# A change to a kernel

A Trainium2 kernel in Tile. Each change is traced through the code before it is run; then its result is given, and at the end why.

## The inputs

From the reference program:

~~~python
D_MODEL = 1024
BATCH = 1
SEQ = 256
DEPTH = 2
GRID_W = 64
CTX_LEN = 256
HEAD_DIM = 64
RET_HEADS = 4
RET_DK = 64
RET_DV = 128
RET_CHUNK = 128
NA_HEADS = 8
NA_ROWS = 8
NA_COLS = 16
GQA_Q_HEADS = 8
GQA_KV_HEADS = 2
GQA_GROUP = GQA_Q_HEADS // GQA_KV_HEADS
Q_BLOCK = 128
D_FF = 4 * D_MODEL
ROPE_BASE = 10000.0
NORM_EPS = 1e-6
NEG_INF = -1e30
RET_QK_W = RET_HEADS * RET_DK
RET_V_W = RET_HEADS * RET_DV
NA_W = NA_HEADS * HEAD_DIM
GQA_Q_W = GQA_Q_HEADS * HEAD_DIM
GQA_KV_W = GQA_KV_HEADS * HEAD_DIM
SPLIT_SIZES = (RET_QK_W, RET_QK_W, RET_V_W, RET_V_W, NA_W, NA_W, NA_W,
               GQA_Q_W, GQA_KV_W, GQA_KV_W, D_MODEL, D_MODEL, D_MODEL)
SPLIT_POINTS = tuple(int(v) for v in np.cumsum(SPLIT_SIZES)[:-1])
IN_W = int(sum(SPLIT_SIZES))
kernel_name = "hybrid_retention_natten_gqa_dit_block"
_drawn_inputs = setup_inputs
def setup_inputs(seed: int = 0) -> dict:
    key = jax.random.key(seed)
    ks = jax.random.split(key, 24)
    f32 = jnp.float32
    d = D_MODEL
    def nrm(k, shape, scale):
        return jax.random.normal(k, shape, f32) * scale
    decay_base = jnp.log(2.0 ** (5.0 + jnp.arange(RET_HEADS, dtype=f32)) - 1.0)
    return {
        "x": nrm(ks[0], (BATCH, SEQ, d), 1.0),
        "c": nrm(ks[1], (BATCH, d), 1.0),
        "ctx": nrm(ks[2], (BATCH, CTX_LEN, d), 1.0),
        "c_ctx": nrm(ks[3], (d,), 1.0),
        "w_mod": nrm(ks[4], (DEPTH, d, 6 * d), 0.5 * d ** -0.5),
        "b_mod": nrm(ks[5], (DEPTH, 6 * d), 0.02),
        "g_pre_mix": 1.0 + nrm(ks[6], (DEPTH, d), 0.1),
        "g_post_mix": 1.0 + nrm(ks[7], (DEPTH, d), 0.1),
        "g_pre_mlp": 1.0 + nrm(ks[8], (DEPTH, d), 0.1),
        "g_post_mlp": 1.0 + nrm(ks[9], (DEPTH, d), 0.1),
        "w_in": nrm(ks[10], (DEPTH, d, IN_W), d ** -0.5),
        "ret_decay_logit": decay_base + nrm(ks[11], (DEPTH, 2, RET_HEADS), 0.1),
        "na_rel_bias": nrm(ks[12], (DEPTH, NA_HEADS, 2 * NA_ROWS - 1, 2 * NA_COLS - 1), 0.1),
        "gqa_q_norm": 1.0 + nrm(ks[13], (DEPTH, HEAD_DIM), 0.1),
        "gqa_k_norm": 1.0 + nrm(ks[14], (DEPTH, HEAD_DIM), 0.1),
        "w_br_ret": nrm(ks[15], (DEPTH, RET_V_W, d), RET_V_W ** -0.5),
        "w_br_na": nrm(ks[16], (DEPTH, NA_W, d), NA_W ** -0.5),
        "w_br_gqa": nrm(ks[17], (DEPTH, GQA_Q_W, d), GQA_Q_W ** -0.5),
        "w_out": nrm(ks[18], (DEPTH, d, d), d ** -0.5),
        "w_mlp_in": nrm(ks[19], (DEPTH, d, D_FF), d ** -0.5),
        "w_mlp_out": nrm(ks[20], (DEPTH, D_FF, d), D_FF ** -0.5),
    }
def setup_inputs(seed=0):
    import zlib
    import numpy as np
    out = dict(_drawn_inputs(seed))
    spreads = {}
    factors = {'na_rel_bias': 8.0, 'gqa_q_norm': 8.0, 'gqa_k_norm': 8.0}
    for name, (base, spread) in spreads.items():
        noise = np.random.default_rng([zlib.crc32(name.encode()), seed]).standard_normal(out[name].shape)
        drawn = base * np.exp(spread * noise) if base else spread * noise
        out[name] = __import__('jax').numpy.asarray(drawn.astype(out[name].dtype))
    for name, factor in factors.items():
        out[name] = (out[name] * factor).astype(out[name].dtype)
    return out
~~~

## The kernel

This version passes the check below. Parts that the changes do not touch are left out, as marked.

~~~python
from contextlib import ExitStack
import numpy as np
import concourse.bass as bass
import concourse.tile as tile
from concourse import mybir
from concourse._compat import with_exitstack
F32 = mybir.dt.float32
F32R = mybir.dt.float32r
I32 = mybir.dt.int32
AF = mybir.ActivationFunctionType
ALU = mybir.AluOpType
AX = mybir.AxisListType
PSUM = bass.MemoryType.PSUM
D = 1024
KC = 8
IN_W = 6912
DFF = 4096
EPS = 1e-6
RQ, RK, RV, RG, NQ, NK, NV, GQ, GK, GA, GB, GC = (
    0, 256, 512, 1024, 1536, 2048, 2560, 3072, 3584, 3840, 4864, 5888)
MANUAL = False
NS = 31
M0A = -28
M0B = -2
MLA = 16
# ... lines 26 to 32 stand in the diff
WSP = 2
NSPL = 7
PB1 = 1
TAIL2 = True
SWAP = (0, 1)
PEO = ((99, 99), (99, 99))
HLD = 2
GAPF = 0
MPE = False
M1A, M1B = 8, 40
# ... lines 43 to 55 stand in the diff
        self.tc, self.engine, self.own = tc, engine, False
    def __getattr__(self, name):
        call = getattr(self.engine, name)
        def go(*a, **k):
            ins = call(*a, **k)
            if Ordered.on or self.own:
                self.tc.keep_in_program_order(ins)
            return ins
        return go
@with_exitstack
def kernel_body(
    ctx: ExitStack,
    tc: tile.TileContext,
    x: bass.AP,
    xc: bass.AP,
    ccol: bass.AP,
    w_mod: bass.AP,
    b_mod: bass.AP,
# ... lines 74 to 77 left out
    relb: bass.AP,
# ... lines 79 to 90 left out
):
    nc = tc.nc
    v_, s_, t_ = Ordered(tc, nc.vector), Ordered(tc, nc.scalar), Ordered(tc, nc.tensor)
    const = ctx.enter_context(tc.tile_pool(name="const", bufs=1))
# ... lines 95 to 98 left out
    wrp = ctx.enter_context(tc.tile_pool(name="wrp", bufs=WR))
    whp = ctx.enter_context(tc.tile_pool(name="whp", bufs=WH))
    wlp = ctx.enter_context(tc.tile_pool(name="wlp", bufs=WH))
# ... lines 102 to 104 left out
    st = {}
    def S(name, dt=F32R):
        return sp.tile([128, 2, 512], dt, tag="s", name=name)
    def HL(name, n=512):
        if n == 512:
            t = S(name)
            return t[:, 0, :], t[:, 1, :]
        t = st.pop(("half", name), None)
        o = 512
        if t is None:
            t = st["half", name] = S(name)
# ... lines 116 to 118 left out
    def T(name, w=512):
        return tp.tile([128, w], F32, tag="t", name=name)
# ... lines 121 to 124 left out
    def att(name="pa"):
        return atp.tile([128, 512], F32, tag="at", name=name)
    def f(ap):
        return ap.bitcast(F32)
    def ts(o, i, s1, s2, o0, o1):
        v_.tensor_scalar(out=o, in0=i, scalar1=s1, scalar2=s2, op0=o0, op1=o1)
    def tt(o, a, b, op):
        return v_.tensor_tensor(out=o, in0=a, in1=b, op=op)
    def stt(o, a, s, b, o0, o1):
        v_.scalar_tensor_tensor(out=o, in0=a, scalar=s, in1=b, op0=o0, op1=o1)
    def split(src, hi, lo, scale=None):
        if scale is None:
            s_.copy(hi, src)
            tt(lo, src, f(hi), ALU.subtract)
        else:
            s_.activation(hi, src, AF.Copy, scale=scale)
            stt(lo, src, scale, f(hi), ALU.mult, ALU.subtract)
    def rsqrt(y, v, a):
        ts(y.bitcast(I32), v.bitcast(I32), -0.5, 1597463007.0, ALU.mult, ALU.add)
        for _ in range(3):
            stt(a, y, -0.5, v, ALU.mult, ALU.mult)
            tt(a, a, y, ALU.mult)
            stt(y, a, 1.5, y, ALU.add, ALU.mult)
    def mm3(ps, a, b, first, last):
        (ah, al), (bh, bl) = a, b
        t_.matmul(ps, ah, bh, start=first, stop=False)
        t_.matmul(ps, ah, bl, start=False, stop=False)
        t_.matmul(ps, al, bh, start=False, stop=last)
    def mm3_pair(outs, keeps, moves):
        for p, (i, j) in enumerate(((0, 0), (0, 1), (1, 0))):
            for o, a, b in zip(outs, keeps, moves):
                t_.matmul(o, a[i], b[j], start=(p == 0), stop=(p == 2))
    ident = const.tile([128, 128], F32, tag="ident", name="ident")
    cosT = const.tile([128, 256], F32, tag="cosT", name="cosT")
    sinT = const.tile([128, 256], F32, tag="sinT", name="sinT")
    rel = const.tile([128, 2, 256], F32, tag="rel", name="rel")
    sel = const.tile([128, 20], F32, tag="sel", name="sel")
# ... lines 162 to 167 stand in the diff
    onesf = const.tile([128, 128], F32, tag="onesf", name="onesf")
    gp = const.tile([128, 4, 8], F32, tag="gp", name="gp")
    gq_gain = const.tile([128, 4], F32, tag="gain", name="gain")
    lgt = const.tile([128, 16], F32, tag="lgt", name="lgt")
    lgn = const.tile([128, 16], F32, tag="lgn", name="lgn")
    lg256 = const.tile([128, 16], F32, tag="lg256", name="lg256")
    queue = []
    loaded = [0]
    pending = []
    def wload(spec):
        ap, k, n, raw_only = spec
        raw = wrp.tile([128, 1024], F32, tag="wr", name="wr")
        nc.sync.dma_start(out=raw.rearrange("p (k n) -> p k n", k=k), in_=ap)
        return raw
    def wsplit(spec, raw):
        ap, k, n, raw_only = spec
        if raw_only:
            return (raw.rearrange("p (k n) -> p k n", k=k),)
        hi = whp.tile([128, 1024], F32R, tag="wh", name="wh")
        lo = wlp.tile([128, 1024], F32R, tag="wl", name="wl")
        s_.copy(hi, raw)
        tt(lo, raw, f(hi), ALU.subtract)
        return (hi.rearrange("p (k n) -> p k n", k=k), lo.rearrange("p (k n) -> p k n", k=k))
    def wspec(w, r0, nk, c0, n, raw_only=False):
        return (w[r0:r0 + 128 * nk, c0:c0 + n].rearrange("(k p) n -> p k n", p=128), nk, n, raw_only)
# ... lines 193 to 262 stand in the diff
                    w = slice(128 * i, 128 * i + 128)
                    mm3(pr[i], (w_[0][:, k, w], w_[1][:, k, w]), hpair(kc, 512), kc == 0, kc == 7)
# ... lines 265 to 304 stand in the diff
        return [([], go)]
    def mod_pe(l, vec):
        name = ("sh1", "sc1", "gt1", "sh2", "sc2", "gt2")[vec]
        def fin(half, ps):
            r = T("r1")
            s_.copy(r[0:1, :], ps[0:1, :])
            gb = T("gb")
            nc.gpsimd.dma_start(
                out=gb, in_=gpost[l, vec // 3, half * 512:half * 512 + 512].partition_broadcast(128))
            bb = T("bb")
            nc.gpsimd.dma_start(
                out=bb, in_=b_mod[l, vec * D + half * 512:vec * D + half * 512 + 512].partition_broadcast(128))
            if half == 0:
                st[l, name, 0] = S("G0", F32)
            pg = att("pg")
            t_.matmul(pg, onesf[0:1, :], r[0:1, :], start=True, stop=True)
            tt(bb, pg, bb, ALU.add)
            tt(st[l, name, 0][:, half, :], bb, gb, ALU.mult)
        def step(half, q):
            def go(ws):
                if q == 0:
                    st["modps"] = mmt("modps")
                ps = st["modps"]
                for k in range(2):
                    kc = 2 * q + k
                    t_.matmul(ps[0:2, :], cs[:, kc, :], ws[0][:, k, :], start=(kc == 0), stop=(kc == 7))
                if q == 3:
                    fin(half, ps)
            return go
        return [([wspec(w_mod[l], 256 * q, 2, vec * D + half * 512, 512, True)], step(half, q))
                for half in range(2) for q in range(4)]
    def mod_dve(l, vec, streams):
        name = ("sh1", "sc1", "gt1", "sh2", "sc2", "gt2")[vec]
        gate = vec in (2, 5)
        M = {}
        def fin1():
            for s in streams:
                a = st.pop(("acc", s))
                M[s] = [S("ahi"), S("alo")]
                split(a, *M[s])
        def fin2():
            if gate:
                for s in streams:
                    G = S(f"G{s}", F32)
                    st[l, name, s] = G
                    for half in range(2):
                        if s == streams[0]:
                            gb = T("gb")
                            st["gb", half] = gb
                            nc.gpsimd.dma_start(
                                out=gb, in_=gpost[l, vec // 3, half * 512:half * 512 + 512].partition_broadcast(128))
                        pg = att("pg")
                        t_.matmul(pg, ones, M[s][0][:, half, :], start=True, stop=False)
                        t_.matmul(pg, ones, M[s][1][:, half, :], start=False, stop=True)
                        tt(G[:, half, :], pg, st["gb", half], ALU.mult)
                return
            ns = len(streams)
            M["r"] = []
            for half in range(2):
                ps = att("pmr")
                for s in streams:
                    for p in range(2):
                        t_.matmul(ps, oneh[:, s, :], M[s][p][:, half, :],
                                  start=(s == 0 and p == 0), stop=(s == ns - 1 and p == 1))
                r = T("r2")
                s_.copy(r[0:2, :], ps[0:2, :])
                M["r"].append(r)
        def fin3():
            o = smp.tile([128, 8, 2], F32, tag=name, name=name, bufs=2)
            st[l, name] = o
            pt = att("pm")
            for half in range(2):
                for j in range(4):
                    jj = 8 * half + 2 * j
                    t_.transpose(pt[:, jj:jj + 2], M["r"][half][0:2, 128 * j:128 * j + 128], ident[0:2, 0:2])
            pt3 = pt[:, 0:16].rearrange("p (j e) -> p j e", e=2)
            for s in streams:
                if vec in (0, 3):
                    v_.tensor_copy(o[:, :, s], pt3[:, :, s])
                else:
                    stt(o[:, :, s], pt3[:, :, s], 1.0, gp[:, 2 * l + vec // 3, :], ALU.add, ALU.mult)
# ... lines 386 to 395 stand in the diff
                    a = st["acc", s]
                    stt(a, w, cs[:, kc, s:s + 1], brow if kc == 0 else a, ALU.mult, ALU.add)
            return go
        fins = [fin1, fin2] if gate else [fin1, fin2, fin3]
        o = [([], step(kc)) for kc in range(8)]
        for g in fins:
            o += [([], lambda ws, g=g: g())] + [([], lambda ws: None)] * GAPF
        return o
    def stats(ms, n, eps, name):
        v = sm(name + "v", 4)
        y = sm(name + "y", 4)
        a = sm(name + "a", 4)
        ts(v[:, 0:n], ms[:, 0:n], eps, -0.5, ALU.add, ALU.mult)
        ts(y[:, 0:n].bitcast(I32), v[:, 0:n].bitcast(I32), -0.5, 519526879.0, ALU.mult, ALU.add)
        cols = [slice(i, i + 1) for i in range(n)]
        for _ in range(3):
            for c in cols:
                stt(a[:, c], y[:, c], y[:, c], v[:, c], ALU.mult, ALU.mult)
            for c in cols:
                stt(y[:, c], a[:, c], 1.5, y[:, c], ALU.add, ALU.mult)
        return y
    def pre_sq(s):
        X = st["X"]
        ms = sm("pms", 4)
        z = st.pop(("zx", s), None)
        for t in range(2):
            j = z[t] if z else S("xj", F32)
            s_.activation(j, X[2 * s + t], AF.Square, scale=1.0 / 32.0, accum_out=ms[:, t:t + 1])
# ... lines 424 to 434 left out
    def pre_tr(kp, s):
        pt = att("ph")
        for j in range(2):
            kc = 2 * kp + j
            for t in range(2):
                t_.transpose(pt[:, 256 * j + 128 * t:256 * j + 128 * t + 128],
                             st["xn", s][t][:, 128 * kc:128 * kc + 128], ident)
        return pt
    def pre_h(l, which, kp, s, pt, js=(0, 1), h32=None):
        sh, sc = ("sh1", "sc1") if which == 0 else ("sh2", "sc2")
        A, B = st[l, sc], st[l, sh]
        if h32 is None:
            h32 = T("h32")
        for j in js:
            kc = 2 * kp + j
            if s == 0:
                st["hT"][kc] = HL("hT", 256 if l and which else 512)
            h = st["hT"][kc]
            c = slice(256 * s, 256 * s + 256)
            i = slice(256 * j, 256 * j + 256)
            s_.activation(h32[:, i], pt[:, i], AF.Identity, scale=A[:, kc, s:s + 1], bias=B[:, kc, s:s + 1])
            v_.tensor_copy(h[0][:, c], h32[:, i])
            tt(h[1][:, c], h32[:, i], f(h[0][:, c]), ALU.subtract)
    def pre_steps(l, which, s):
        return [([], lambda ws: pre_xn(s, pre_sq(s)))] + [
            ([], lambda ws, kp=kp: pre_h(l, which, kp, s, pre_tr(kp, s))) for kp in range(4)]
    def post(l, gname, tb, z, ms, eps):
        y = stats(ms, 1, eps, "q")
        X = st["X"][tb]
        stt(X, z, y[:, 0:1], X, ALU.mult, ALU.add)
        st.setdefault(("zx", tb // 2), []).append(z)
    def load_x(ntb):
        if "X" not in st:
            st["X"] = []
        for tb in range(len(st["X"]), ntb):
            X = S("X", F32)
# ... lines 471 to 474 left out
    def mid():
        for u in st.pop("mid", ()):
            u()
    def hpair(kc, n):
        h = st["hT"][kc]
        return (h[0][:, 0:n], h[1][:, 0:n])
    def projA(l, c0, n, done):
        def go(ws):
            ps = mmt()
            for kc in range(8):
                if kc == 4:
                    mid()
                mm3(ps[:, 0:n], (ws[0][:, kc, :], ws[1][:, kc, :]), hpair(kc, n), kc == 0, kc == 7)
            done(ps)
        return ([wspec(w_in[l], 0, 8, c0, 128)], go)
    def projB(l, c0, done):
        steps = []
        def step(q):
            def go(ws):
                if q == 0:
                    st["pB"] = [mmt(f"pB{i}") for i in range(4)]
                for tb in range(4):
                    if tb == 2:
                        mid()
                    for k in range(2):
                        kc = 2 * q + k
                        h = st["hT"][kc]
                        c = slice(128 * tb, 128 * tb + 128)
                        mm3(st["pB"][tb], (h[0][:, c], h[1][:, c]), (ws[0][:, k, :], ws[1][:, k, :]), kc == 0, kc == 7)
# ... lines 504 to 506 left out
        for q in range(4):
            steps.append(([wspec(w_in[l], 256 * q, 2, c0, 512)], step(q)))
        return steps
    def rope(q):
        sh = T("rsh")
        v_.stream_shuffle(out=sh[:, 0:256], in_=q[:, 0:256], mask=[(i + 16) % 32 for i in range(32)])
        tt(q[:, 0:256], q[:, 0:256], cosT, ALU.mult)
        tt(sh[:, 0:256], sh[:, 0:256], sinT, ALU.mult)
        tt(q[:, 0:256], q[:, 0:256], sh[:, 0:256], ALU.add)
    def decay_setup(l):
        lgs = slice(8 * l, 8 * l + 8)
        for h in range(4):
            d = S("D", F32)
            d4 = d.rearrange("p a (g b) -> p a g b", g=2)
            t1, t2 = T("d1"), T("d2")
# ... lines 522 to 525 left out
            ts(t1, rl, 0.0, lf, ALU.max, ALU.mult)
            ts(t2, rl, 0.0, nb, ALU.min, ALU.mult)
            tt(t1, t1, t2, ALU.add)
            s_.activation(d4[:, :, 1, :], two(t1), AF.Exp)
            t3 = T("d3")
            s_.activation(t3, rl, AF.Exp, scale=lf, bias=lg256[:, 8 * l + h:8 * l + h + 1])
            s_.activation(d4[:, :, 0, :], rel, AF.Exp, scale=nb, bias=lg256[:, 8 * l + 4 + h:8 * l + 5 + h])
            tt(d4[:, :, 0, :], d4[:, :, 0, :], two(t3), ALU.add)
            st[l, "D", h] = d
    def ret_units(l, n):
        lat_only = n == 256
        units = []
        def s1(pair):
            def go():
                q, k = st["rq"][pair], st["rk"][pair]
                halves = (slice(0, 64), slice(64, 128))
# ... lines 542 to 551 left out
                for ks, qs, part in groups:
                    ps = [att("ra") for _ in hs]
                    w = 512 // len(ks)
                    for i, kk in enumerate(ks):
                        o = slice(w * i, w * i + w)
# ... lines 557 to 559 left out
                    for h, t in zip(hs, ps):
                        d = st[l, "D", h].rearrange("p a (g b) -> p a g b", g=2)
                        a32 = T("a32")
                        tt(a32.rearrange("p (a b) -> p a b", a=2), t.rearrange("p (a b) -> p a b", a=2), part(d), ALU.mult)
                        a = S("ahl")
                        split(a32, a[:, 0, :], a[:, 1, :])
                        st["rA", h].append(a)
            return go
        def s2(h):
            def go():
                at = st.pop(("rA", h))
                o = att("ro")
                vv = st["rv"]
                e = slice(128 * h, 128 * h + 128)
                if lat_only:
                    todo = [(i, at[i // 2], slice(256 * (i % 2), 256 * (i % 2) + 256), slice(0, 256)) for i in range(4)]
                else:
                    todo = [(2 + i, at[1 + i], slice(0, 512), slice(0, 512)) for i in range(2)]
                    todo += [(i, at[0], slice(256 * i, 256 * i + 256), slice(0, 256)) for i in range(2)]
                for z, (i, a, c, oc) in enumerate(todo):
                    mm3(o[:, oc], (vv[i][:, 0, e], vv[i][:, 1, e]), (a[:, 0, c], a[:, 1, c]), z == 0, z == 3)
                if h == 0:
                    st["ro"] = [S("ro", F32) for _ in range(2)]
                s_.copy(st["ro"][h // 2][:, h % 2, 0:n], o[:, 0:n])
            return go
        def s3():
            nb = n // 128
            pm = att("rms")
            for h in range(4):
                sq = T("rsq")
                s_.activation(sq[:, 0:n], st["ro"][h // 2][:, h % 2, 0:n], AF.Square)
                for tb in range(nb):
                    t_.matmul(pm[:, 4 * tb + h:4 * tb + h + 1], sq[:, 128 * tb:128 * tb + 128], sel[:, 0:1],
                              start=True, stop=True)
            v, y, a = sm("r4v", 16), sm("r4y", 16), sm("r4a", 16)
            w = slice(0, 4 * nb)
            v_.tensor_scalar_add(out=v[:, w], in0=pm[:, w], scalar1=EPS)
            rsqrt(y[:, w], v[:, w], a[:, w])
            pt = att("rmt")
            for tb in range(nb):
                t_.transpose(pt[0:4, 128 * tb:128 * tb + 128], y[:, 4 * tb:4 * tb + 4], ident)
            hl = S("rinv4")
            split(pt[0:4, 0:n], hl[0:4, 0, 0:n], hl[0:4, 1, 0:n])
            st["rinv4"] = hl
        def s4(h):
            def go():
                if h == 0:
                    st["yret"] = []
                pb = att("rb")
                for p in range(2):
                    t_.matmul(pb[:, 0:n], selr[:, 128 * h:128 * h + 128], st["rinv4"][0:4, p, 0:n],
                              start=(p == 0), stop=(p == 1))
                o = st["ro"][h // 2][:, h % 2, 0:n]
                tt(o, o, st["rg"][h // 2][:, h % 2, 0:n], ALU.mult)
                tt(o, o, pb[:, 0:n], ALU.mult)
                y = HL("yret", n)
                split(o, *y)
# ... lines 617 to 626 left out
    def attn_units(l, n, kind):
# ... lines 628 to 630 left out
        def scores(outs, hs, qc, kc_):
            if na:
                q, k = st["nq"][hs[0] // 2], st["nk"][hs[0] // 2]
                rows = [slice(64 * (h % 2), 64 * (h % 2) + 64) for h in hs]
                mm3_pair(outs, [(q[0][r, qc], q[1][r, qc]) for r in rows], [(k[0][r, kc_], k[1][r, kc_]) for r in rows])
            else:
                for ps, h in zip(outs, hs):
                    q, k = st["gq"][h // 2][h % 2], st["gk"][h // 4]
                    t_.matmul(ps, q[:, qc], k[:, 0, kc_], start=True, stop=False)
                    t_.matmul(ps, q[:, qc], k[:, 1, kc_], start=False, stop=True)
# ... lines 641 to 645 left out
        def s1(hs, qb):
            def latent():
                c = slice(128 * qb, 128 * qb + 128)
                pss = [att("sl") for _ in hs]
                scores(pss, hs, c, slice(0, 512))
                for h, ps in zip(hs, pss):
                    nm = sm("nm", 2)
                    if na:
                        bt = st["bt", h]
                        b0 = (2 - 2 * qb) * 64
                        m1 = sm("m1", 2)
                        v_.tensor_tensor_reduce(out=ps[:, 0:256], in0=ps[:, 0:256], in1=bt[:, b0:b0 + 256],
                                                scale=1.0, scalar=-3.0e38, op0=ALU.add, op1=ALU.max,
# ... lines 659 to 666 left out
                    p = T("P")
                    su = sm("su", 2)
                    s_.activation(p, ps, AF.Exp, scale=sc, bias=nm[:, 0:1], accum_out=su[:, 0:1])
# ... lines 670 to 672 left out
            def context():
                pss = [att("sc") for _ in hs]
                for b in range(2):
                    c = slice(256 + 128 * b, 384 + 128 * b)
                    scores([ps[:, 256 * b:256 * b + 256] for ps in pss], hs, c, slice(256, 512))
                for h, ps in zip(hs, pss):
# ... lines 679 to 681 left out
                        v_.tensor_scalar_mul(out=nm, in0=m1, scalar1=-1.0)
                    else:
                        stt(nm, m1, -1.0, st["qsc"][:, 2:4, h], ALU.mult, ALU.mult)
                    p = T("P")
                    for b in range(2):
                        c = slice(256 * b, 256 * b + 256)
                        sc = 1.0 if na else st["qsc"][:, 2 + b, h:h + 1]
                        s_.activation(p[:, c], ps[:, c], AF.Exp, scale=sc, bias=nm[:, b:b + 1], accum_out=su[:, b:b + 1])
                    v_.reciprocal(out=su, in_=su)
                    for b in range(2):
                        c = slice(256 * b, 256 * b + 256)
                        v_.tensor_scalar_mul(out=p[:, c], in0=p[:, c], scalar1=su[:, b:b + 1])
                    st.setdefault(("P", yname, h), []).append(p)
            def go():
# ... lines 696 to 702 stand in the diff
            def go():
                P = st.pop(("P", yname, h))
                PT = []
                for g in range(2 if lat_only else 3):
                    pt = att("pt")
                    for a in range(2):
                        for b in range(2):
                            if g == 0:
                                src = P[b][:, 128 * a:128 * a + 128]
                            elif lat_only:
                                src = P[b][:, 256 + 128 * a:384 + 128 * a]
                            elif a == 0:
                                src = P[b][:, 128 + 128 * g:256 + 128 * g]
                            else:
                                src = P[2][:, 256 * b + 128 * g - 128:256 * b + 128 * g]
                            t_.transpose(pt[:, 256 * a + 128 * b:256 * a + 128 * b + 128], src, ident)
                    p = S("PT")
                    split(pt, p[:, 0, :], p[:, 1, :])
# ... lines 721 to 723 left out
        def s3(h):
            def go():
                PT = st.pop(("PT", yname, h))
                o = att("po")
                if lat_only:
                    todo = [(i, PT[i // 2], slice(256 * (i % 2), 256 * (i % 2) + 256), slice(0, 256)) for i in range(4)]
                else:
                    todo = [(2 + i, PT[1 + i], slice(0, 512), slice(0, 512)) for i in range(2)]
                    todo += [(i, PT[0], slice(256 * i, 256 * i + 256), slice(0, 256)) for i in range(2)]
                for z, (i, P, c, oc) in enumerate(todo):
                    v = vsl(h, i)
                    for p in range(2):
                        t_.matmul(o[:, oc], v, P[:, p, c], start=(z == 0 and p == 0), stop=(z == 3 and p == 1))
                if h == 0:
                    st[yname] = []
                if h % 2 == 0:
                    st["y32"] = T("y32")
                y = st["y32"]
                tl = T("ylo")
                s_.copy(tl[0:64, 0:n], o[64:128, 0:n])
                tt(y[64 * (h % 2):64 * (h % 2) + 64, 0:n], o[0:64, 0:n], tl[0:64, 0:n], ALU.add)
                if h % 2:
                    yo = HL(yname, n)
                    split(y[:, 0:n], *yo)
# ... lines 748 to 758 left out
        d1, d2, d3 = ORD[l]
        for t in range(8 + max(d1, d2, d3) // 3 + 1):
# ... lines 761 to 766 left out
    def mixer(l):
# ... lines 768 to 770 left out
        def r_q(which):
            def done(ps, nn, sc):
                q = T("rqk")
                s_.activation(q[:, 0:nn], ps[:, 0:nn], AF.Copy, scale=sc)
                rope(q)
                o = HL(which, nn)
                split(q[:, 0:nn], *o)
                st.setdefault(which, []).append(o)
            return done
        def reset(ws):
            for nm_ in ("rq", "rk", "rv", "nq", "nk", "nv", "gq"):
                st.pop(nm_, None)
        steps.append(([], reset))
        def rg_done(c):
            def done(ps):
                if c == 0:
                    st["rg"] = [S("rg", F32) for _ in range(2)]
                t = T("rgt")
                s_.activation(t[:, 0:n], ps[:, 0:n], AF.Tanh, scale=0.5)
                stt(st["rg"][c // 2][:, c % 2, 0:n], t[:, 0:n], 1.0, ps[:, 0:n], ALU.add, ALU.mult)
# ... lines 791 to 798 left out
        else:
            st["qkdone"] = lambda i, ps: r_q("rk" if i // 2 else "rq")(ps, 512, 0.125 if i // 2 else 1.0)
            steps += prologue()
            steps.append(([], lambda ws: st.pop("X")))
        steps.append(([], lambda ws: decay_setup(l)))
        def v_done(which):
            def done(tb, ps):
                o = S(which)
                if which == "nv":
                    v4 = o.rearrange("p a b -> p (a b)").rearrange("p (h t e) -> p h t e", h=8, t=2)
                    split(ps.rearrange("p (h e) -> p h e", h=8), v4[:, :, 0, :], v4[:, :, 1, :])
                else:
                    split(ps, o[:, 0, :], o[:, 1, :])
# ... lines 812 to 815 left out
        def gkv(ws4):
            ss = sm("gss", 8)
            kvs = []
            for pr in range(2):
                ps = mmt("gkv")
                for t in range(2):
                    tb = 2 * pr + t
                    c = slice(128 * tb, 128 * tb + 128)
                    for kc in range(8):
                        w = ws4[2 * (kc // 4):2 * (kc // 4) + 2]
                        h = st["hT"][kc]
                        mm3(ps[:, 256 * t:256 * t + 256], (h[0][:, c], h[1][:, c]),
                            (w[0][:, kc % 4, :], w[1][:, kc % 4, :]), kc == 0, kc == 7)
                kv = T("kv")
                s_.copy(kv, ps)
                kvs.append(kv)
                k3 = kv.rearrange("p (t e) -> p t e", t=2)[:, :, 0:128]
                sq = T("ksq")
                sq3 = sq[:, 0:256].rearrange("p (t e) -> p t e", t=2)
                tt(sq3, k3, k3, ALU.mult)
                v_.tensor_reduce(out=ss[:, 4 * pr:4 * pr + 4], in_=sq[:, 0:256].rearrange("p (a e) -> p a e", e=64),
                                 axis=AX.X, op=ALU.add)
            v, y, a = sm("gkv_v", 8), sm("gkv_y", 8), sm("gkv_a", 8)
            ts(v, ss, 1.0 / 64.0, EPS, ALU.mult, ALU.add)
            rsqrt(y, v, a)
            gv = S("gv")
            pt = att("gkt")
            for tb in range(4):
                kv = kvs[tb // 2]
                o = 256 * (tb % 2)
                c = slice(128 * tb, 128 * tb + 128)
# ... lines 847 to 909 left out
        def merge_steps(b, g0, yname, i=0):
# ... lines 911 to 981 left out
        lo, hi = PEO[l]
        for i, m in enumerate(main):
            order = lo <= i < hi
# ... lines 985 to 991 left out
    def gemm_b_steps(w, r0, nk, act, tbs, done, end=False):
        steps = []
        def step(ch, qs):
            def go(ws):
                if qs[0] == 0:
                    st["pO"] = {i: mmt(f"pO{i}") for i in tbs}
                for tb in tbs:
                    c = slice(128 * tb, 128 * tb + 128)
                    for i, q in enumerate(qs):
                        for k in range(2):
                            kc = 2 * q + k
                            a = st[act][kc]
                            mm3(st["pO"][tb], (a[0][:, c], a[1][:, c]), (ws[2 * i][:, k, :], ws[2 * i + 1][:, k, :]),
                                kc == 0, kc == nk - 1)
# ... lines 1006 to 1008 left out
        for ch in range(2):
# ... lines 1010 to 1012 left out
            for g in qs:
                steps.append(([wspec(w, r0 + 256 * q, 2, 512 * ch, 512) for q in g], step(ch, g)))
        return steps
    def wout_steps(l, s):
        def done(ch, tb, ps):
            if ch == 0:
# ... lines 1019 to 1022 left out
                st["z"].append(S("z", F32))
                st["zms"].append(smp.tile([128, 4], F32, tag="zms", name="zms", bufs=6))
            z, ms = st["z"][tb], st["zms"][tb]
            j = T("zj")
            s_.activation(j, ps, AF.Square, scale=1.0 / 32.0, accum_out=ms[:, 1 + ch:2 + ch])
            tt(z[:, ch, :], ps, st[l, "gt1", tb // 2][:, ch, :], ALU.mult)
            if ch == 1:
                tt(ms[:, 0:1], ms[:, 1:2], ms[:, 2:3], ALU.add)
                post(l, "gt1", tb, z, ms, 4.0 * EPS)
        return gemm_b_steps(w_out[l], 0, 8, "yT", (2 * s, 2 * s + 1), done, END[l][s])
    def mlp_steps(l, pre):
# ... lines 1034 to 1036 left out
        def m1(q, c, streams):
            def go(ws):
# ... lines 1039 to 1043 left out
                k = slice(256 * streams[0], 256 * streams[-1] + 256)
                ps = mmt()[:, k]
                for kc in range(8):
                    h = st["hT"][kc]
                    mm3(ps, (ws[0][:, kc, :], ws[1][:, kc, :]), (h[0][:, k], h[1][:, k]), kc == 0, kc == 7)
                r = T("rl")[:, k]
                s_.activation(r, ps, AF.Relu)
                s_.activation(r, r, AF.Square)
                split(r, o[0][:, k], o[1][:, k])
            return ([wspec(w_m1[l], 0, 8, 1024 * q + 128 * c, 128)], go)
        def done(q):
            def go(ch, tb, ps):
                if q == 0 and ch == 0:
                    if tb == 0:
                        st["z"] = []
                    st["z"].append(S("z", F32))
# ... lines 1060 to 1062 left out
                else:
                    tt(z[:, ch, :], z[:, ch, :], ps, ALU.add)
                if q == 3:
# ... lines 1066 to 1068 left out
                    j = T("zj")
                    s_.activation(j, z[:, ch, :], AF.Square, scale=1.0 / 32.0, accum_out=ms[:, 1 + ch:2 + ch])
                    tt(z[:, ch, :], z[:, ch, :], st[l, "gt2", tb // 2][:, ch, :], ALU.mult)
                    if ch == 1:
                        tt(ms[:, 0:1], ms[:, 1:2], ms[:, 2:3], ALU.add)
                        post(l, "gt2", tb, z, ms, EPS)
            return go
        def last(ch, tb, ps):
            if ch == 0:
                if tb == 0:
                    st["z"], st["zms"] = [], []
                st["z"].append(S("z", F32))
                st["zms"].append(smp.tile([128, 4], F32, tag="zms", name="zms", bufs=6))
            z, ms = st["z"][tb], st["zms"][tb]
            j = T("zj")
            s_.activation(j, ps, AF.Square, scale=1.0 / 32.0, accum_out=ms[:, 1 + ch:2 + ch])
            tt(z[:, ch, :], ps, st[l, "gt2", 0][:, ch, :], ALU.mult)
            if ch == 1:
                tt(ms[:, 0:1], ms[:, 1:2], ms[:, 2:3], ALU.add)
# ... lines 1088 to 1092 left out
        def put(tb):
            X, z, y = st["X"][tb], st["z"][tb], st["y", tb]
            for a in range(2):
                stt(X[:, a, :], z[:, a, :], y[:, 0:1], X[:, a, :], ALU.mult, ALU.add)
# ... lines 1097 to 1113 left out
            if q < 3:
                steps += gemm_b_steps(w_m2[l], 1024 * q, 8, "u", (0, 1, 2, 3), done(q))
            else:
                steps += gemm_b_steps(w_m2[l], 1024 * q, 8, "u", (0, 1), done(q))
                steps += [None]
                steps += gemm_b_steps(w_m2[l], 1024 * q, 8, "u", (2, 3), done(q))
        return steps
    def setup():
        nc.sync.dma_start(out=cc, in_=ccol)
        nc.gpsimd.dma_start(out=ident, in_=ident_in)
        nc.gpsimd.dma_start(out=gp, in_=gpre)
        nc.gpsimd.dma_start(out=sel, in_=sel_in)
        v_.memset(brow, 0.0)
        th = sm("cth", 8, 2)
# ... lines 1128 to 1133 stand in the diff
        nc.gpsimd.dma_start(out=sinT, in_=sin_in)
        nc.gpsimd.dma_start(out=rel, in_=rel_in)
        nc.gpsimd.dma_start(out=gq_gain, in_=gains)
        sel4 = T("sel4")
        nc.gpsimd.dma_start(out=sel4[0:4], in_=sel4_in)
        v_.tensor_copy(selr, sel4[0:4])
        v_.memset(onesf, 1.0)
        v_.tensor_copy(ones, onesf)
        v_.tensor_copy(oneh[:, 0, :], brow[:, 0, 0:128])
        v_.tensor_copy(oneh[:, 1, :], brow[:, 0, 0:128])
        v_.tensor_copy(oneh[:, 0, 0:1], onesf[:, 0:1])
        v_.tensor_copy(oneh[:, 1, 1:2], onesf[:, 0:1])
        a, b, e, p = sm("lga", 16), sm("lgb", 16), sm("lge", 16), sm("lgp", 16)
        ts(a, lgt, -1.0, None, ALU.mult, ALU.bypass)
        tt(a, a, lgt, ALU.min)
        s_.activation(e, a, AF.Exp)
        v_.tensor_scalar_add(out=a, in0=e, scalar1=2.0)
        v_.reciprocal(out=a, in_=a)
        tt(e, e, a, ALU.mult)
        tt(b, e, e, ALU.mult)
        v_.memset(p, 2.0 / 17.0)
        for k in (15, 13, 11, 9, 7, 5, 3, 1):
            tt(p, p, b, ALU.mult)
            v_.tensor_scalar_add(out=p, in0=p, scalar1=2.0 / k)
        tt(p, p, e, ALU.mult)
        stt(lgt, lgt, 0.0, p, ALU.min, ALU.subtract)
        v_.tensor_scalar_mul(out=lgn, in0=lgt, scalar1=-1.0)
        v_.tensor_scalar_mul(out=lg256, in0=lgt, scalar1=256.0)
    def mods(*a):
        o = []
        for l, vec, streams in a:
            o += mod_dve(l, vec, streams)
        return o
    def weave_steps(main, fill):
        o, k = [], 0
        for i, m in enumerate(main):
            o.append(m)
            while k < len(fill) and (k + 1) * len(main) <= (i + 1) * len(fill):
# ... lines 1172 to 1209 left out
    specs = [s for ws, _ in steps for s in ws]
# ... lines 1211 to 1219 left out
    def cut():
        k = done_s[0]
        if k in held:
            with tc.issue_after(held[k].ins):
                ready[k] = wsplit(specs[k], raws.pop(k))
        else:
            ready[k] = wsplit(specs[k], raws.pop(k))
        done_s[0] += 1
    held = {}
    def ahead(i):
        lim = min(bars) if bars else len(specs)
        while done_l[0] < min(len(specs), i + LD):
            raws[done_l[0]] = wload(specs[done_l[0]])
            done_l[0] += 1
            if done_s[0] < min(done_l[0], i + SPL, lim):
                cut()
        while done_s[0] < min(done_l[0], i + SPL, lim):
            cut()
    def run():
        i = 0
        for ws, go in steps:
            if go is barrier:
                for k in range(HLD):
                    held[bars[0] + k] = st["xn_ins"]
                bars.pop(0)
                continue
            if ws and i == 0:
                with tc.issue_after(st["hold_sp"].ins), tc.issue_after(st["hold_act"].ins):
                    ahead(i + len(ws) - 1)
            elif ws:
                ahead(i + len(ws) - 1)
            got = ()
            for _ in ws:
                got += tuple(ready.pop(i))
# ... lines 1254 to 1260 left out
_INS = ['x', 'xc', 'ccol', 'w_mod', 'b_mod', 'gpre', 'gpost', 'w_in', 'decay', 'relb', 'gains', 'w_br', 'w_out',
        'w_m1', 'w_m2', 'ident', 'cos', 'sin', 'rel', 'sel', 'sel4']
def _constants():
# ... lines 1264 to 1274 left out
    sel = np.zeros((128, 20), np.float32)
    for h in range(4):
        sel[:, 4 * h + h] = 1.0 / 128.0
    sel[0:64, 16] = 1.0 / 64.0
    sel[64:128, 17] = 1.0 / 64.0
    sel[[0, 2, 4], 18] = 1.0
    sel[[1, 3, 4], 19] = 1.0
# ... lines 1282 to 1327 left out
~~~

## The check

Each version is built for the chip and then run in the instruction-level simulator with its race detector on. The run must end, and the outputs must be finite and agree with the reference within bounds. A version can fail by a data race, a semaphore race, a deadlock, NaN or inf, wrong values, a read of memory that it has not written, or a refusal by the build. The simulator fills memory that was never written with NaN and refuses most reads of bytes that still belong to an earlier tile. Tile gives a tile its slot at its first write; tiles of one tag take their slots in the order in which the code first writes them, while other ready work may be reordered; a deadlock over slots is found when the kernel is built. The race detector takes semaphore waits and drains, with what follows from them, as order. Queue order serves between TensorE's matmuls and transposes, except in the row-tile case below; on another engine it does not order a compute instruction's write after an earlier compute instruction's read, whatever the distance. It also counts as data races, when nothing orders them, two engines on one PSUM bank and 32-partition quadrant, reads included; two matmuls from different row tiles of one tiling mode into one bank and quadrant; and two Pool instructions in which different Q7 cores both read or both write the same 16 partitions, the cores being counted from each operand's start partition. A wait on an engine's compute instruction covers its earlier compute instructions. Most reads of SBUF or PSUM bytes last written under another tensor's name are refused, padding included.

## Change 1, to the kernel above

~~~diff
--- before.py
+++ after.py
@@ -26,7 +26,6 @@
 MLB = 2
 NT = 8
 NB2 = 5
-C1 = 0
 WR = 3
 WH = 3
 WLD = 3
@@ -43,13 +42,9 @@
 XLATE = True
 END = ((0, 0), (1, 0))
 ORD = ((0, 4, 5), (0, 4, 8))
-RW = 2
-PLD = 4
 FILL = (((0, 9), (9, 21), (21, 33)), ((0, 9), (7, 22), (22, 39)))
-PLAN = ["c4 t0 a0 c5 r0 f0 h0 c9 g0 c13",
-        "a1 t1 r1 c14 f1 h1 c18",
-        "a2 r2 c19 g1 t2 f2 h2",
-        "a3 t3 r3 c20 f3 h3 g2"]
+PLAN = "t0 a0 c0 r0 f0 d0 h0 g0 a1 r1 t1 c1 f1 d1 h1 a2 r2 t2 g1 c2 f2 d2 h2 a3 r3 t3 g2 c3 f3 d3 h3"
+GATE = 14
 class Ordered:
     on = False
     def __init__(self, tc, engine):
@@ -162,6 +157,9 @@
     selr = const.tile([4, 512], F32R, tag="selr", name="selr")
     cc = const.tile([128, 8, 2], F32, tag="cc", name="cc")
     cs = const.tile([128, 8, 2], F32, tag="cs", name="cs")
+    csz = const.tile([128, 8, 32], F32, tag="csz", name="csz")
+    selp = const.tile([128, 2], F32, tag="selp", name="selp")
+    late = const.tile([128, 1], F32, tag="late", name="late")
     brow = const.tile([128, 2, 512], F32, tag="brow", name="brow")
     ones = const.tile([128, 128], F32R, tag="ones", name="ones")
     oneh = const.tile([128, 2, 128], F32R, tag="oneh", name="oneh")
@@ -193,70 +191,63 @@
     def prologue():
         pr = []
         M = {}
-        raw, rdy = {}, {}
+        raw, hi, rdy = {}, {}, {}
         md = lambda kp: [wspec(w_mod[0], 512 * hf, 4, v * D + 256 * kp, 256) for v in range(2) for hf in range(2)]
         gm = lambda kp: [wspec(w_in[0], 256 * kp, 2, RQ, 512)]
         wts = md(0) + gm(0) + md(1) + gm(1) + md(2) + gm(2) + md(3) + gm(3)
-        mi = (0, 5, 10, 15)
-        gi = (4, 9, 14, 19)
-        def load(n):
-            while len(raw) < min(n, len(wts)):
-                i = len(raw)
-                ap, k, _, _ = wts[i]
-                t = S("pr", F32) if i % RW else wrp.tile([128, 2, 512], F32, tag="wr", name="pr")
+        flat = lambda t, k: t.rearrange("p a b -> p (a b)").rearrange("p (k n) -> p k n", k=k)
+        def load():
+            for i, (ap, k, _, _) in enumerate(wts):
+                t = wrp.tile([128, 2, 512], F32, tag="wr", name="pr") if i % 5 == 4 and i < 15 else S("pr", F32)
                 raw[i] = t
-                st["hold_sp"] = nc.sync.dma_start(
-                    out=t.rearrange("p a b -> p (a b)").rearrange("p (k n) -> p k n", k=k), in_=ap)
-        def cut(n):
-            while len(rdy) < min(n, len(wts)):
-                i = len(rdy)
-                load(i + PLD)
-                t, k = raw[i], wts[i][1]
-                hi = whp.tile([128, 2, 512], F32R, tag="wh", name="pwh") if i % 3 == 0 else S("pwh")
-                lo = wlp.tile([128, 2, 512], F32R, tag="wl", name="pwl") if i % 3 == 0 else S("pwl")
-                st["hold_act"] = s_.copy(hi, t)
-                st["hold"] = tt(lo, t, f(hi), ALU.subtract)
-                rdy[i] = [u.rearrange("p a b -> p (a b)").rearrange("p (k n) -> p k n", k=k) for u in (hi, lo)]
+                st["hold_sp"] = nc.sync.dma_start(out=flat(t, k), in_=ap)
+                if i == GATE:
+                    st["late"] = nc.gpsimd.tensor_copy(out=late, in_=t[:, 0, 0:1])
+        def cast(kp):
+            hi[kp] = whp.tile([128, 2, 512], F32R, tag="wh", name="pwh")
+            st["hold_act"] = s_.copy(hi[kp], raw[5 * kp + 4])
+        def cut(kp):
+            lo = wlp.tile([128, 2, 512], F32R, tag="wl", name="pwl")
+            st["hold"] = tt(lo, raw[5 * kp + 4], f(hi[kp]), ALU.subtract)
+            rdy[kp] = [flat(u, 2) for u in (hi[kp], lo)]
         def init():
-            msr = S("msr")
-            v_.tensor_copy(msr[:, 0, :], brow[:, 0, :])
-            v_.tensor_copy(msr[:, 1, :], brow[:, 0, :])
-            msr = msr.rearrange("p a b -> p (a b)").rearrange("p (k m) -> p k m", k=8)
-            v_.tensor_copy(msr[:, :, 0:2], cs)
-            tt(msr[:, :, 2:4], cs, f(msr[:, :, 0:2]), ALU.subtract)
-            M["msr"] = msr
+            M["bias"] = [S("bias", F32) for _ in range(2)]
+            for i, t in enumerate(M["bias"]):
+                v_.memset(t, 0.0)
+                for kp in range(2):
+                    c = 512 * i + 256 * kp
+                    nc.gpsimd.dma_start(
+                        out=t[0:2, kp, :].rearrange("o (v n) -> o v n", v=2),
+                        in_=b_mod[0, 0:2 * D].partition_broadcast(2).rearrange("o (v n) -> o v n", v=2)[:, :, c:c + 256])
+            for j in range(4):
+                r = slice(32 * j, 32 * j + 2)
+                v_.tensor_copy(selp[r, :], ident[r, r])
             for n_ in ("sh1", "sc1"):
                 st[0, n_] = smp.tile([128, 8, 2], F32, tag=n_, name=n_, bufs=2)
             pr.extend(mmt(f"pr{i}") for i in range(4))
         def mod(kp):
-            ps = att("modps")
+            ps = M["ps", kp] = att("modps")
             for i in range(4):
                 v, hf = i // 2, i % 2
-                w = rdy[mi[kp] + i]
+                w = flat(raw[5 * kp + i], 4)
                 for k in range(4):
-                    for p in range(2):
-                        t_.matmul(ps[:, 256 * v:256 * v + 256], M["msr"][:, 4 * hf + k, :], w[p][:, k, :],
-                                  start=(hf == 0 and k == 0 and p == 0), stop=(hf == 1 and k == 3 and p == 1))
-            M["ps", kp] = ps
+                    t_.matmul(ps[32 * k:32 * k + 32, 256 * v:256 * v + 256], csz[:, 4 * hf + k, :], w[:, k, :],
+                              start=(hf == 0), stop=(hf == 1))
         def row(kp):
-            s_.copy(st["r5", kp][0:4, :], M["ps", kp][0:4, :])
-        def bias(kp):
-            r5 = st["r5", kp] = T("r5")
-            nc.gpsimd.dma_start(out=r5[4:5, :].rearrange("o (v n) -> o v n", v=2),
-                                in_=b_mod[0:1, 0:2 * D].rearrange("o (v n) -> o v n", v=2)[:, :, 256 * kp:256 * kp + 256])
+            r = M["r", kp] = T("r5")
+            tt(r, M["ps", kp], M["bias"][kp // 2][:, kp % 2, :], ALU.add)
         def fin(kp):
-            r5 = st.pop(("r5", kp))
+            r = M.pop(("r", kp))
             pt = att("pm")
             for j in range(4):
-                t_.matmul(pt[:, 2 * j:2 * j + 2], r5[0:5, 128 * j:128 * j + 128], sel[0:5, 18:20],
-                          start=True, stop=True)
+                t_.matmul(pt[:, 2 * j:2 * j + 2], r[:, 128 * j:128 * j + 128], selp, start=True, stop=True)
             p3 = pt[:, 0:8].rearrange("p (j e) -> p j e", e=2)
             hs = slice(2 * kp, 2 * kp + 2)
             v_.tensor_copy(st[0, "sh1"][:, hs, :], p3[:, 0:2, :])
             for s in range(2):
                 stt(st[0, "sc1"][:, hs, s], p3[:, 2:4, s], 1.0, gp[:, 0, hs], ALU.add, ALU.mult)
         def gemm(kp):
-            w_ = rdy[gi[kp]]
+            w_ = rdy[kp]
             for k in range(2):
                 for i in range(4):
                     kc = 2 * kp + k
@@ -265,40 +256,37 @@
         def go(ws):
             Ordered.on = True
             load_x(4)
-            load(PLD)
-            for kp in range(2):
-                bias(kp)
+            load()
             init()
             sq = [pre_sq(0)]
             pre_xn(0, sq[0])
             sq.append(pre_sq(1))
-            cut(C1)
             pre_xn(1, sq[1])
-            for kp, plan in enumerate(PLAN):
-                for c in plan.replace("_", " ").split():
-                    o, n = c[0], int(c[1:])
-                    if o == "c":
-                        cut(n)
-                    elif o == "a":
-                        mod(n)
-                    elif o == "r":
-                        row(n)
-                    elif o == "t":
-                        ph = [pre_tr(n, s) for s in range(2)]
-                    elif o == "f":
-                        fin(n)
-                        if n < 2:
-                            bias(n + 2)
-                    elif o == "h":
-                        h32 = [T("h32") for _ in range(2)]
-                        for j in range(2):
-                            for s in range(2):
-                                pre_h(0, 0, n, s, ph[s], (j,), h32[s])
-                    elif o == "g":
-                        gemm(n)
+            ph = {}
+            for c in PLAN.split():
+                o, n = c[0], int(c[1:])
+                if o == "c":
+                    cast(n)
+                elif o == "d":
+                    cut(n)
+                elif o == "a":
+                    mod(n)
+                elif o == "r":
+                    row(n)
+                elif o == "t":
+                    ph[n] = [pre_tr(n, s) for s in range(2)]
+                elif o == "f":
+                    fin(n)
+                elif o == "h":
+                    h32 = [T("h32") for _ in range(2)]
+                    for j in range(2):
+                        for s in range(2):
+                            pre_h(0, 0, n, s, ph[n][s], (j,), h32[s])
+                elif o == "g":
+                    gemm(n)
             Ordered.on = False
             gemm(3)
-            with tc.issue_after(st["hold"].ins):
+            with tc.issue_after(st["hold"].ins), tc.issue_after(st["late"].ins):
                 setup2()
             for i in range(4):
                 st["qkdone"](i, pr[i])
@@ -386,10 +374,11 @@
         def step(kc):
             def go(ws):
                 w = mrp.tile([128, 2, 512], F32, tag="mr", name="mr")
-                nc.gpsimd.dma_start(
-                    out=w, in_=w_mod[l, 128 * kc:128 * kc + 128, vec * D:vec * D + D].rearrange("p (a n) -> p a n", a=2))
-                if kc == 0:
-                    nc.gpsimd.dma_start(out=brow[0:1], in_=b_mod[l:l + 1, vec * D:vec * D + D].rearrange("o (a n) -> o a n", a=2))
+                with tc.issue_after(st["late"].ins):
+                    nc.gpsimd.dma_start(
+                        out=w, in_=w_mod[l, 128 * kc:128 * kc + 128, vec * D:vec * D + D].rearrange("p (a n) -> p a n", a=2))
+                    if kc == 0:
+                        nc.gpsimd.dma_start(out=brow[0:1], in_=b_mod[l:l + 1, vec * D:vec * D + D].rearrange("o (a n) -> o a n", a=2))
                 for s in streams:
                     if kc == 0:
                         st["acc", s] = S("acc", F32)
@@ -696,7 +685,8 @@
                 if na and qb == 0:
                     for h in hs:
                         bt = st["bt", h] = btp.tile([128, 384], F32, tag="bt", name="bt")
-                        nc.gpsimd.dma_start(out=bt, in_=relb[l, h])
+                        with tc.issue_after(st["late"].ins):
+                            nc.gpsimd.dma_start(out=bt, in_=relb[l, h])
                 context() if qb == 2 else latent()
             return go
         def s2(h):
@@ -1128,6 +1118,8 @@
         s_.activation(th, cc, AF.Tanh, scale=0.5)
         stt(th, th, 1.0, cc, ALU.add, ALU.mult)
         v_.tensor_scalar_mul(out=cs, in0=th, scalar1=0.5)
+        v_.memset(csz, 0.0)
+        v_.tensor_copy(csz[:, :, 0:2], cs)
     def setup2():
         nc.gpsimd.dma_start(out=lgt, in_=decay.partition_broadcast(128))
         nc.gpsimd.dma_start(out=cosT, in_=cos_in)
~~~

### Trace

1. Hunks in order.
- Constants: `C1`, `RW` and `PLD` go, `PLAN` becomes one string, and `GATE = 14` is new.
- Const pool: `csz` [128,8,32], `selp` [128,2] and `late` [128,1] are new names.
- Prologue: loading is done up front into tag "s" and tag "wr". Modulation runs as plain F32 matmuls into four 32-partition strips of one "at" bank. Bias is added on VectorE, and `fin` contracts against `selp`.
- `go`: a plan loop with `ph` kept per `kp`; `setup2` is issued after `late`.
- `mod_dve` and the `relb` load: DMAs are issued after `late`.
- `setup`: `csz` is memset, then its first two columns are filled.

2. Loads. `i % 5 == 4 and i < 15` puts i = 4, 9, 14 in tag "wr", and `WR = 3` gives three slots. The other 17, including i = 19, take "s". The list per `kp` is four `md` specs and one `gm`, so `raw[5 * kp + 4]` is the gemm weight and `raw[5 * kp + i]` for i = 0..3 is the modulation weight; for kp = 3 these are 19 and 15..18. Every index matches its spec. Does `GATE` name a loaded tile? At i = 14 the DMA precedes the copy, and `t[:, 0, 0:1]` is [128,1], equal to `late`; GpSimd reads SBUF, which is legal.

3. Slots in "s". Assuming NS is the pool's count, which its constructor on a left-out line would settle, 4 X, 17 raw and 2 bias make 23 of 31, leaving 8. Each `a` item frees four raw tiles, while each `h` item takes two "hT" tiles. Do the early tiles outnumber the slots? The release points of `pre_xn` lie on left-out lines, so the total is not formed exactly; the printed lines show no overrun.

4. `cast` and `cut`. Three "wh" and three "wl" slots serve kp 0..2; c3 comes after g0, g1 and g2 in the plan, and `gemm(0)` is the last reader of `hi[0]`. The plan has d0 before h0 and g0, so `rdy[0]` exists at `gemm(0)`. At the tail d3 precedes the final `gemm(3)`. That order holds for all four passes.

5. `csz`. `v_.memset(csz, 0.0)` covers all 128 x 256 elements, and `v_.tensor_copy(csz[:, :, 0:2], cs)` follows `cs`. So each `csz[:, 4 * hf + k, :]` is [128,32] with two live columns and thirty zeros, all written.

6. `mod(kp)`. Output `ps[32 * k:32 * k + 32, 256 * v:...]` starts at 0, 32, 64 or 96: one column tile each, with K = 128 covering all rows, so no differing row tiles meet in the bank. By the Trainium skill's PSUM page a start matmul clears written bits for the bank in the quadrants it writes. In quadrant k the sequence is v0 hf0 (start), v0 hf1 (adds), v1 hf0 (start), v1 hf1 (adds). The second start clears the bits of the finished v0 group, whose data stays. Values are sound: strip k holds chunks k and 4 + k. All 128 partitions and 512 columns of `ps` are written.

7. Bias. `v_.memset(t, 0.0)` fills each bias tile, and then the DMA writes rows 0:2. For i = 0, kp = 0 and 1 give c = 0 and 256; for i = 1 they give 512 and 768, so `M["bias"][kp // 2][:, kp % 2, :]` is the right slice. Bias sits only in strip 0, so it is added once. `row` reads one PSUM and one SBUF operand and writes all of `r`, 128 x 512. Nothing unwritten enters through `r`.

8. `selp`, a new name: who writes it? Its only writes are
`r = slice(32 * j, 32 * j + 2)` and `v_.tensor_copy(selp[r, :], ident[r, r])`.
For j = 0, rows 0,1; j = 1, rows 32,33; j = 2, rows 64,65; j = 3, rows 96,97. That is eight rows of 128. `setup` memsets `csz`, `brow` and `onesf`, and the diff adds no memset of `selp`. Being a new name, it cannot be written by any unprinted unchanged line.

9. Who reads it? `t_.matmul(pt[:, 2 * j:2 * j + 2], r[:, 128 * j:128 * j + 128], selp, start=True, stop=True)`. The contraction covers all 128 partitions, with `selp` whole as the moving operand. Rows 2..31, 34..63, 66..95 and 98..127 are read without ever having been written: 120 rows of two floats. Do the zeros in `r` on those rows mask them? `r` is indeed zero there (zero columns of `csz`, zero bias), but zero times NaN is NaN, so the contraction is not shielded. The old code read `sel[0:5, 18:20]`, a fully loaded constant, so the fault is new.

10. Could something else have put finite data there? `const` has `bufs=1` and `selp` is a tile of its own, so no earlier tile of the tag shares the slot. The first trip, `f0`, already meets the read, and every schedule does, since no writer exists to be moved ahead of it. Consequence, if the reads were let through: `p3` would be NaN, `sh1` and `sc1` with it, then `hT` and everything after.

11. Remaining places. `issue_after(st["late"].ins)` around Pool DMAs adds only same-queue edges behind a copy that needs DMA 14, and DMA 14 needs a fresh "wr" slot, so no cycle is visible. Bias DMAs are traced after the `late` copy and do not feed it. `ph[n]` is used in `h` after its own `t`: t1 comes before h1, t2 before h2 and t3 before h3.

12. Weighing. Strips, bias and indices hold. The certain fault is the first `fin(0)`: `selp` is read over 128 partitions with eight written. It is a read of never-written memory, whose NaN would be the alternative way it shows. The forecast is a failure as an unwritten read, with NaN on the way as the close second label.

Verdict before the run: it reads memory that it has not written, or goes out of bounds (chance of passing: 4 in 100).

### Result

The version read memory that it had not written, or went out of bounds.

~~~text
RuntimeError: Attempt to read data for sbuf tensor selp_97 (id: 15) accessed memory that's partially uninitialized
~~~

## Trying a fix

Steps 8 and 9 found this fault: the message's `selp_97` is the new `selp` tile, and "partially uninitialized" fits its eight written rows of 128. A zero fill before the four diagonal copies is needed; narrowing the contraction would drop strips.

~~~diff
--- before.py
+++ after.py
@@ -220,4 +220,5 @@
                         out=t[0:2, kp, :].rearrange("o (v n) -> o v n", v=2),
                         in_=b_mod[0, 0:2 * D].partition_broadcast(2).rearrange("o (v n) -> o v n", v=2)[:, :, c:c + 256])
+            v_.memset(selp, 0.0)
             for j in range(4):
                 r = slice(32 * j, 32 * j + 2)
~~~

The memset writes all 128 rows before the four copies and before every `fin`, so the contraction sums the four strips against ones and zeros. `csz`, the bias tiles, `late` and `r` are already fully written. No tile or slot is added, and Tile orders the overlapping writes. The first failure stopped the run early, so a race or wrong values may still be hidden in the later prologue or behind the `late` edges, but the indices and strips hold on paper. Chance of passing: 88 in 100.

The patched version passed the check.

The run confirms that the zero fill lets this check pass, with the rest of the change in place. It does not show what a chip does, since the patched version was not run on one. The patch cures the fault, because the fill supplies values that the selector needs, and it gives up no part of the change. The added work is one VectorE write of a [128, 2] tile. No other printed place needs the same mending.

## Why change 1 failed

The deciding rule starts from the statement of the check, that a version can fail by a read of memory that it has not written: for an operand of a plain matmul such a read fails, whatever the other operand holds. Before the change the contraction was held to `r5[0:5, ...]` and `sel[0:5, 18:20]`: `row` wrote rows 0-3 of `r5`, the bias DMA wrote row 4, and `sel` was loaded whole.

On a chip the harm is unclear. `row` makes `r` zero on those rows, from the zero columns of `csz` and the zeroed bias, so finite leftovers would contribute nothing, while a leftover NaN or infinity would reach `sh1` and `sc1`. Not run.

The trace in hindsight. The deciding steps are 8 and 9, and both findings hold. One detail of step 8 is false: it counts `onesf` among the memsets of `setup`, but `v_.memset(onesf, 1.0)` stands in `setup2`; this does not touch `selp`. Step 3 rested on left-out lines, as it said, for the slot release in `pre_xn`. The patched version keeps the load, slot and `late` ordering code, so its pass settles those doubts for this check. The trace named no second fault, and the run showed none.

To carry over. When a matmul is widened to contract over more partitions, count for each operand the rows that its writes cover: zeros in the other operand do not excuse unwritten rows.
